# A change to a kernel

A Trainium2 kernel in raw Bass. Each change is traced through the code before it is run; then its result is given, and at the end why.

## The inputs

From the reference program:

~~~python
D_MODEL = 1024
BATCH = 1
SEQ = 1024
DEPTH = 1
DEC_BATCH = 8
DEC_SEQ = 4
PAST_LEN = 1024
PAGE_SIZE = 128
D_MIX = D_MODEL
D_A = D_MIX // 2
A_GROUPS = 8
A_GDIM = D_A // A_GROUPS
CHUNK = 128
D_B = D_MIX - D_A
NSA_HEADS = 8
HEAD_DIM = D_B // NSA_HEADS
NSA_KV_HEADS = 2
HPG = NSA_HEADS // NSA_KV_HEADS
KV_DIM = NSA_KV_HEADS * HEAD_DIM
CMP_LEN = 32
CMP_STRIDE = 16
CMP_HID = 2 * HEAD_DIM
SEL_BLOCK = 64
SEL_TOP = 16
WINDOW = 512
QBLOCK = 128
REL_BUCKETS = 32
REL_MAX_DIST = 128
MEM_LEN = 256
XA_HEADS = 4
XA_HEAD_DIM = D_MODEL // XA_HEADS
D_FF = 2816
CONV_W = 3
D_IN = 2 * D_A + D_B + 6 * KV_DIM + 3 * NSA_HEADS
NORM_EPS = 1e-6
NEG_INF = -1e30
FORCE_BONUS = 1e4
kernel_name = 'nsa_gmlp_hybrid_step'
~~~

The reference program's inputs, by name, type and shape:

~~~text
x_prompt: float32 [1, 1024, 1024]
x_sample: float32 [8, 4, 1024]
mem_prompt: float32 [1, 256, 1024]
cache_cmp_k: float32 [1, 80, 128, 2, 64]
cache_cmp_v: float32 [1, 80, 128, 2, 64]
cache_sel_k: float32 [1, 80, 128, 2, 64]
cache_sel_v: float32 [1, 80, 128, 2, 64]
cache_win_k: float32 [1, 8, 512, 2, 64]
cache_win_v: float32 [1, 8, 512, 2, 64]
cache_mem_k: float32 [1, 8, 256, 4, 256]
cache_mem_v: float32 [1, 8, 256, 4, 256]
state_conv: float32 [1, 8, 2, 2816]
page_table: int32 [8, 8]
g_mix: float32 [1, 1024]
w_in: float32 [1, 1024, 2328]
w_s: float32 [1, 8, 128, 128]
b_s: float32 [1, 8, 128]
ln_v_g: float32 [1, 512]
ln_v_b: float32 [1, 512]
w_cmp1_k: float32 [1, 32, 64, 128]
b_cmp1_k: float32 [1, 128]
w_cmp2_k: float32 [1, 128, 64]
b_cmp2_k: float32 [1, 64]
pe_cmp_k: float32 [1, 32, 64]
w_cmp1_v: float32 [1, 32, 64, 128]
b_cmp1_v: float32 [1, 128]
w_cmp2_v: float32 [1, 128, 64]
b_cmp2_v: float32 [1, 64]
pe_cmp_v: float32 [1, 32, 64]
rel_bias: float32 [32, 8]
g_a: float32 [1, 512]
g_b: float32 [1, 512]
w_o: float32 [1, 1024, 1024]
g_xa: float32 [1, 1024]
g_mem: float32 [1, 1024]
w_xq: float32 [1, 1024, 1024]
w_mk: float32 [1, 1024, 1024]
w_mv: float32 [1, 1024, 1024]
w_xo: float32 [1, 1024, 1024]
g_ffn: float32 [1, 1024]
w_up: float32 [1, 1024, 2816]
w_gate: float32 [1, 1024, 2816]
conv_w: float32 [1, 3, 2816]
conv_b: float32 [1, 2816]
w_down: float32 [1, 2816, 1024]
g_final: float32 [1024]
~~~

## The kernel

This version passes the check below. Parts that the changes do not touch are left out, as marked.

~~~python
import math
from contextlib import ExitStack
import numpy as np
import concourse.bass as bass
from concourse import mybir
F32 = mybir.dt.float32
F32R = mybir.dt.float32r
I32 = mybir.dt.int32
ALU = mybir.AluOpType
ACT = mybir.ActivationFunctionType
AX = mybir.AxisListType
P = 128
D = 1024
# ... lines 14 to 16 left out
T = SEQ + NS * TS
# ... lines 18 to 33 left out
FF = 2816
FC = FF // P
# ... lines 36 to 60 left out
    def __init__(self, nc, K, tag, x, gain, pieces, sq, root, bank, adds=3, chunks=KD):
        S = K.sem
        self.chunks, self.halves = chunks, chunks // 4
        self.nc, self.K, self.x, self.gain, self.pieces, self.sq, self.r, self.bank, self.adds = \
            nc, K, x, gain, pieces, sq, root, bank, adds
        self.squared, self.summed, self.total, self.std = (S(f"{tag}_{n}") for n in ("squares", "sums", "total", "std"))
# ... lines 67 to 93 left out
    def root(self, act, p, free=None):
# ... lines 95 to 113 left out
def gather(sp, K, half, name, first=0, count=NS // 2):
# ... lines 115 to 133 left out
def mixer_parts(nc):
    WR = TMW - 2 * DA
    with ExitStack() as mem:
        sb = lambda name, shape, side="left": mem.enter_context(nc.sbuf_tensor(name, shape, F32R, side=side))
# ... lines 138 to 148 left out
def output_parts(nc):
    with ExitStack() as mem:
        sb = lambda name, shape: mem.enter_context(nc.sbuf_tensor(name, shape, F32R))
        x3_high, x3_low = sb("out_x_high", [P, 4, T]), sb("out_x_low", [P, 4, T])
        sb("out_pad", [P, O_VT - 8 * T])
        w_high, w_low = sb("out_w_high", [P, 2, D]), sb("out_w_low", [P, 2, D])
    with ExitStack() as mem:
        mem.enter_context(nc.sbuf_tensor("first_pad", [P, 2 * KD * T], F32))
        first = mem.enter_context(nc.sbuf_tensor("first_xo", [P, 2, D], F32))
    return x3_high, x3_low, w_high, w_low, first
def mixer_inputs(nc, K, I, O):
# ... lines 160 to 191 left out
    f_high, f_low, done, taken, u_made = S("fm_w_high"), S("fm_w_low"), S("fm_product"), S("fm_taken"), S("u_made")
    oh_came, product, rows, stored = S("bias_came"), S("bias_product"), S("bias_rows"), S("bias_dram")
    cuts = [(a, min(a + 512, L)) for a in range(0, L, 512)]
    def landing(i):
# ... lines 196 to 563 left out
def compress_phase(nc, K, I, O):
# ... lines 565 to 573 left out
    first, hidden, second, out, biased = S("cmp_first"), S("cmp_hidden"), S("cmp_second"), S("cmp_out"), S("cmp_bias")
# ... lines 575 to 577 left out
    ones, sums = c[:, 168:169], [c[:, 320 + P * v:320 + P * (v + 1)] for v in range(2)]
# ... lines 579 to 717 left out
def sample_attention(nc, K, I):
# ... lines 719 to 733 left out
    came_c, zeroed, prep = K.sample_came, S("sa_zeroed"), S("sa_prep")
    pb, bias_done, scores, taken = S("sa_bias_product"), S("sa_bias"), S("sa_scores"), S("sa_scores_taken")
# ... lines 736 to 926 left out
def prompt_attention(nc, K, I):
    S = K.sem
    ar = K.big[:, O_HT:BIG]
    first = K.first_strips
# ... lines 931 to 940 left out
    turned, copied, pv, o_taken = S("pa_turned"), S("pa_turned_taken"), S("pa_pv"), S("pa_o_taken")
# ... lines 942 to 1113 left out
def mix_output(nc, K, I, O, mkt, mv, qx):
    S = K.sem
    M, FM = K.top[:, O_M:O_FM], K.top[:, O_FM:O_VT]
    in_high, in_low = K.mix_parts[0], K.mix_parts[1]
    x3_high, x3_low, w_high, w_low = K.out_parts[:4]
    xg = K.memory
    landing = [FM[:, 6336 + D * u:6336 + D * (u + 1)] for u in range(2)]
# ... lines 1121 to 1140 left out
    squared, summed, total, std, inverted = S("xa_squares"), S("xa_sums"), S("xa_total"), S("xa_std"), S("xa_inverted")
# ... lines 1142 to 1154 left out
    with nc.Block() as block:
# ... lines 1156 to 1175 left out
        def _(act):
# ... lines 1177 to 1188 left out
            def x_square(c):
# ... lines 1190 to 1192 left out
                nc.scalar.activation(x_sq[c % 2] if c else acc, K.XT[:, c, :], ACT.Square).then_inc(squared, 1)
            for s in range(STEPS + 2):
# ... lines 1195 to 1198 left out
                if s >= 2:
# ... lines 1200 to 1202 left out
                    nc.scalar.activation(in_high[:, k:k + 4, a:b], x[:, :, a:b], ACT.Copy).then_inc(ht_high, 1)
# ... lines 1204 to 1222 left out
            for p, (a, b) in enumerate(PIECES):
                act.wait_ge(total, p + 1)
# ... lines 1225 to 1228 left out
        def _(dve):
            def low_weights(n):
# ... lines 1231 to 1233 left out
                nc.vector.tensor_tensor(w_low[:, n % 2], landing[n % 2], w_high[:, n % 2], ALU.subtract).then_inc(w_made, 1)
            def x_lows(c):
                h, l = x_part(c)
                dve.wait_ge(x_high, c + 1)
                nc.vector.scalar_tensor_tensor(l, K.XT[:, c, :], K.gains[:, 2, c:c + 1], h, ALU.mult, ALU.subtract).then_inc(x_low, 1)
# ... lines 1239 to 1244 left out
            for s in range(STEPS + 2):
# ... lines 1246 to 1250 left out
                if s >= 2:
# ... lines 1252 to 1254 left out
                    nc.vector.tensor_tensor(in_low[:, k:k + 4, a:b], x[:, :, a:b], in_high[:, k:k + 4, a:b], ALU.subtract).then_inc(ht_low, 1)
# ... lines 1256 to 1264 left out
            for c in range(KD):
                for x, (a, b) in enumerate(PIECES):
                    dve.wait_ge(wo_done, 3 * c + x + 1)
                    nc.vector.tensor_tensor(K.XT[:, c, a:b], K.bank[BANKS[c % 2][x]][:, 0:b - a], K.XT[:, c, a:b], ALU.add).then_inc(added, 1)
# ... lines 1269 to 1290 left out
        def _(pe):
# ... lines 1292 to 1345 left out
            def spread(p):
# ... lines 1347 to 1350 left out
                nc.tensor.matmul(K.bank[4 + p % 2][:, 0:b - a], K.ones[:, :], acc[:, a:b], start=True, stop=True).then_inc(total, 1)
# ... lines 1352 to 1372 left out
class CrossSample:
    def __init__(self, K):
# ... lines 1375 to 1378 left out
        after = [slot(top, o) for o in (0, 2048, O_FM, O_FM + 2048)]
# ... lines 1380 to 1387 left out
        self.zeroed, self.q_ready = S("xs_zeroed"), S("xs_q")
# ... lines 1389 to 1392 left out
def cross_prompt(nc, K, I, qx, mkt, mv, sample):
# ... lines 1394 to 1400 left out
    turned, taken, pv, o_taken, vch = S("xp_turned"), S("xp_turned_taken"), S("xp_pv"), S("xp_o_taken"), S("xp_dve")
    with nc.Block() as block:
# ... lines 1403 to 1409 left out
        def _(pool):
            nc.gpsimd.memset(sample.qbd, 0.0).then_inc(sample.zeroed, 1)
        @block.tensor
        def _(pe):
# ... lines 1414 to 1422 left out
            def turn(t):
                pe.wait_ge(probs, t + 1)
                for b in range(2):
                    if t:
                        pe.wait_ge(taken, 2 * (t - 1) + b + 1)
# ... lines 1428 to 1431 left out
            def out(t):
                for b in range(2):
                    pe.wait_ge(taken, 2 * t + b + 1)
# ... lines 1435 to 1453 left out
        def _(dve):
# ... lines 1455 to 1471 left out
            dve.wait_ge(sample.zeroed, 1)
# ... lines 1473 to 1475 left out
            for t in range(n):
                for b in range(2):
# ... lines 1478 to 1480 left out
                    nc.vector.tensor_copy(pt[t % 2][:, 4 * b:4 * b + 4, :],
                                          K.bank[4 + b][:, :].rearrange("p (b n) -> p b n", b=4)).then_inc(taken, 1)
# ... lines 1483 to 1487 left out
        def _(act):
# ... lines 1489 to 1497 left out
            def out(t):
                for b in range(2):
                    act.wait_ge(pv, 2 * t + b + 1)
                    nc.scalar.activation(K.HT[:, 4 * b:4 * b + 4, t * P:(t + 1) * P],
                                         K.bank[6 + b][:, :].rearrange("p (c n) -> p c n", c=4), ACT.Copy).then_inc(o_taken, 1)
# ... lines 1503 to 1510 left out
def cross_sample(nc, K, I, sample, landing, w_came):
# ... lines 1512 to 1515 left out
    neg, exps, probs, turned, taken = S("xs_negmax"), S("xs_exp"), S("xs_probs"), S("xs_turned"), S("xs_turned_taken")
# ... lines 1517 to 1519 left out
    with nc.Block() as block:
        @block.sync
        def _(sp):
# ... lines 1523 to 1535 left out
            for c in range(2):
                sp.dma_start(landing[c], I["w_xo"][c]).then_inc(w_came[c], 16)
        @block.tensor
        def _(pe):
            pe.wait_ge(sample.q_ready, KD)
            for half in range(2):
# ... lines 1542 to 1556 left out
                pe.wait_ge(taken, half + 1)
# ... lines 1558 to 1572 left out
        def _(dve):
            link = Chain(dve, vch)
            def lows(first, last):
                for c in range(first, last):
                    dve.wait_ge(parted, c + 1)
                    nc.vector.tensor_tensor(low[:, c, 0:SEQ], K.HT[:, c, 0:SEQ], high[:, c, 0:SEQ], ALU.subtract)
            for half in range(2):
# ... lines 1580 to 1586 left out
                nc.vector.tensor_copy(pt, K.bank[1][:, 0:2 * P].rearrange("p (m r) -> p m r", m=2)).then_inc(taken, 1)
# ... lines 1588 to 1597 left out
        def _(act):
            for half in range(2):
# ... lines 1600 to 1604 left out
                for c in range(4 * half, 4 * half + 4):
                    nc.scalar.activation(high[:, c, 0:SEQ], K.HT[:, c, 0:SEQ], ACT.Copy).then_inc(parted, 1)
HALF, QUART = T // 2, T // 4
BLK = 4 * P
# ... lines 1609 to 1616 stand in the diff
    with ExitStack() as shown:
        b_plain = shown.enter_context(nc.sbuf_tensor("ff_in_plain", [P, KD * T], F32))
    high, low = sb("ff_in_high", [P, KD, T], F32R), sb("ff_in_low", [P, KD, T], F32R)
    landing = sb("ff_weights", [P, 2, D])
    mid = sb("ff_row", [P, 2704])
    w_high = sb("ff_weights_high", [P, 2, D], F32R)
    w_low = sb("ff_weights_low", [P, 2, D], F32R, side="right")
    state = sb("ff_state", [P, FC * 16], side="right")
    with ExitStack() as shown:
        t_plain = shown.enter_context(nc.sbuf_tensor("ff_sums_plain", [P, 4, 4, HALF], F32, side="right"))
        acts_plain = shown.enter_context(nc.sbuf_tensor("ff_acts_plain", [P, KD * T], F32, side="right"))
    t_low = sb("ff_sums_low", [P, 4, 4, HALF], F32R, side="right")
    t_high = sb("ff_sums_high", [P, 4, 4, HALF], F32R, side="right")
# ... lines 1630 to 1634 left out
    ext = mid[:, 0:1074]
    rows = [mid[:, 1074:1074 + T], x[:, 5120 + 2 * T:5120 + 3 * T]]
    root = [K.x_tail[:, 256:256 + HALF], mid[:, 2130:2130 + HALF]]
    co = mid[:, 2660:2704].rearrange("p (c n) -> p c n", c=FC)
    prev = state[:, 0:FC * 16].rearrange("p (c n) -> p c n", c=FC)
    cwb = K.x_tail[:, 800:800 + FC * 4].rearrange("p (c n) -> p c n", c=FC)
    es = ext[:, 1026:1074].rearrange("p (n q) -> p n q", n=NS)
    XR = t_plain[:, :, :, :].rearrange("p i k n -> p (i k n)").rearrange("p (c n) -> p c n", c=KD)
    flat = lambda a: a.rearrange("p k n -> p (k n)")
    th_flat = t_high[:, :, :, :].rearrange("p i k n -> p (i k n)")
# ... lines 1645 to 1648 left out
    for of, plain in ((th_flat, acts_plain), (high_flat, b_plain)):
        by = lambda a, o: a[:, o:o + 4 * T].rearrange("p (c n) -> p c n", c=4)
        acts.append((by(of, 0), by(of, 4 * T), by(plain, 4 * T)))
# ... lines 1652 to 1655 left out
    squared, summed, total, std, inverted = S("ffn_squares"), S("ffn_sums"), S("ffn_total"), S("ffn_std"), S("ffn_inverted")
    spilled, x_scaled = [S(f"ff_x_spilled{i}") for i in range(2)], S("ff_x_scaled")
    XB = KD // 2
    BANKS = [(0, 1, 2), (5, 6, 7)]
    w_split, low_done = ([S(f"ff_{s}_{y}") for s in ("up", "gate")] for y in ("high", "low"))
    t_sum, t_split, t_made, t_made_pool = S("ff_t_sum"), S("ff_t_high"), S("ff_t_low"), S("ff_t_low_pool")
    block_sum, block_high, block_low = S("ff_block_sum"), S("ff_block_high"), S("ff_block_low")
    small, zeroed = S("ff_small_came"), S("ff_zeroed")
    ended, copied, taken = S("ff_products"), S("ff_partial_copied"), S("ff_products_taken")
    scaled_up, conv_done, gelu_done, vch = S("ff_up_scaled"), S("ff_conv_done"), S("ff_gelu"), S("ff_dve")
    act_made, act_kept = S("ff_act"), [S(f"ff_act_kept{i}") for i in range(2)]
# ... lines 1667 to 1678 left out
    CL_ = FC - 1
    def slot_of(j):
        if j < 4:
            at = slice(BLK * (j % 2), BLK * (j % 2) + BLK)
            return w_high[:, j // 2, at], w_low[:, j // 2, at]
        o = 2 * BLK * (j - 4)
        return early[:, o:o + BLK], early[:, o + BLK:o + 2 * BLK]
    def moving(j):
        if j in (3, 2, 4, 5):
            i = {4: 0, 2: 1, 3: 2, 5: 3}[j]
            return t_high[:, i], t_low[:, i]
# ... lines 1690 to 1703 stand in the diff
        if b >= 40:
            o = 2 * BLK * (b - 40)
            return low_flat[:, o:o + BLK], low_flat[:, o + BLK:o + 2 * BLK]
        return slot_of(RING[b % 7])
    parts = [(p, c, c + (4 if p < E else 2)) for p in range(E + 1) for c in range(0, KD, 4 if p < E else 2)]
    LOADS = [(0, 0, 8)] + [(g, h, 4) for g in range(1, 6) for h in range(2)]
    with nc.Block() as block:
        @block.sync
        def _(sp):
            def spill(c):
                if c >= 2:
                    sp.wait_ge(x_scaled, c - 1)
                sp.wait_ge(added, 3 * (c + 1))
                sp.dma_start(K.x_dram[:, c, :], K.XT[:, c, :]).then_inc(spilled[c % 2], 16)
            def up_gate(c):
# ... lines 1719 to 1726 stand in the diff
                    sp.dma_start(landing[:, s], I[name][c]).then_inc(came[s], 16)
            def keep(c):
                sp.wait_ge(act_made, c + 1)
                sp.dma_start(K.acts_dram[c], rows[c % 2]).then_inc(act_kept[c % 2], 16)
            def load_acts(g):
# ... lines 1732 to 1734 left out
                if g == 1:
                    sp.wait_ge(ended, END1)
                elif g > 1:
                    sp.wait_ge(down_done, TILE * (g - 1))
                for c in range(a, b):
                    sp.wait_ge(act_kept[c % 2], 16 * (c // 2 + 1))
                    sp.dma_start(acts[g % 2][2][:, c - a, :], K.acts_dram[c]).then_inc(a_came[c - a], 16)
            def load_down(n):
                g, h, blocks = LOADS[n]
# ... lines 1744 to 1750 stand in the diff
                sp.wait_ge(low_done[n % 2], n // 2)
                sp.dma_start(landing[:, n % 2], I["w_xo"][n]).then_inc(came[n % 2], 16)
            for c in range(KD):
                n = c + 4
                if n < KD + 2:
                    sp.wait_ge(low_done[n % 2], n // 2)
                    of = I["w_xo"][n] if n < KD else I[("w_up", "w_gate")[n - KD]][0]
                    sp.dma_start(landing[:, n % 2], of).then_inc(came[n % 2], 16)
# ... lines 1759 to 1762 left out
            for c in range(1, CL_):
                up_gate(c + 1)
                keep(c - 1)
            for i in range(2):
                sp.wait_ge(spilled[i], 16 * XB)
            sp.wait_ge(ended, 2 + block_at(CL_ - 1, 6))
# ... lines 1769 to 1772 left out
            keep(CL_ - 1)
            load_acts(1)
            load_down(1)
            sp.wait_ge(conv_done, FC)
            sp.dma_start(O["conv_p"], co).then_inc(K.out_sem, 16)
            sp.dma_start(O["conv_s"], prev).then_inc(K.out_sem, 16)
            keep(CL_)
# ... lines 1780 to 1784 left out
            for n, (p, c, e) in enumerate(parts):
# ... lines 1786 to 1790 left out
        def _(pool):
            def first(s):
                pool.wait_ge(w_split[s], XB + 1)
                nc.gpsimd.tensor_tensor(w_low[:, s], landing[:, s], w_high[:, s], ALU.subtract).then_inc(low_done[s], 1)
            def t_part(n, i):
                pool.wait_ge(t_split, n)
                nc.gpsimd.tensor_tensor(t_low[:, i], t_plain[:, i], t_high[:, i], ALU.subtract).then_inc(t_made_pool, 1)
            def blocks(c):
                for j in range(7):
                    h, l = slot_of(j)
                    of = {0: landing[:, 0, 0:BLK], 1: landing[:, 0, BLK:D], 2: temp[1], 3: temp[2], 4: temp[0],
# ... lines 1802 to 1819 stand in the diff
                h, l = down_block(b)
                o = w * (b if g == 0 else b % 4)
                pool.wait_ge(d_split, b + 1)
                nc.gpsimd.tensor_tensor(l[:, 0:w], flat(landing[:, :, :])[:, o:o + w], h[:, 0:w], ALU.subtract).then_inc(d_low, 1)
        @block.tensor
        def _(pe):
            def plain(s, q, of, ks=range(KD)):
                a, b = ENDS[q]
                for k in ks:
                    ws = slice(k * P, (k + 1) * P)
                    for n, (wt, h) in enumerate(((w_high, high), (w_high, low), (w_low, high))):
                        last = nc.tensor.matmul(K.bank[of][:, 0:QUART], wt[:, s, ws], h[:, k, a:b],
                                                start=k + n == 0, stop=k == KD - 1 and n == 2)
                return last
            def product(c, j):
# ... lines 1835 to 1837 left out
                pe.wait_ge(block_low, block_at(c, j))
                for q in range(2):
                    for k in range(4):
                        ws = slice(k * P, (k + 1) * P)
                        for m, (wt, xs) in enumerate(((wh, xh), (wh, xl), (wl, xh))):
                            last = nc.tensor.matmul(K.bank[2 * slot + q][:, 0:QUART], wt[:, ws], xs[:, k, q * QUART:(q + 1) * QUART],
                                                    start=opens and k + m == 0, stop=k == 3 and m == 2,
# ... lines 1845 to 1873 stand in the diff
                product(c, 6)
            def down_tile(bank, piece, o, g, b):
                lo, hi = piece
# ... lines 1877 to 1879 left out
                for c in range(n):
                    ws = slice(c * P, (c + 1) * P)
                    for m, (wt, xs) in enumerate(((wh, ah), (wl, ah), (wh, al))):
# ... lines 1883 to 1885 left out
            def terms(bank, slot, p, k, xh, xl):
                a, b = PIECES[p]
                ws = slice(k * P, (k + 1) * P)
                for m, (wt, h) in enumerate(((w_high, xh), (w_high, xl), (w_low, xh))):
# ... lines 1890 to 1902 left out
            pe.wait_ge(low_done[0], XB + 1)
            pe.wait_ge(added, 3 * (KD - 1))
            for k in range(KD):
                pe.wait_ge(low_made, k + 1)
                for q in range(4):
                    last = plain(0, q, q, (k,))
            last.then_inc(ended, 1)
            pe.wait_ge(added, PRODUCTS)
            pe.wait_ge(summed, KD - 1)
            for q, (a, b) in enumerate(ENDS):
                nc.tensor.matmul(K.bank[4 + q][:, 0:QUART], K.ones[:, :], acc[:, a:b], start=True, stop=True).then_inc(total, 1)
            pe.wait_ge(low_done[1], XB + 1)
            for q in range(4):
# ... lines 1916 to 1925 stand in the diff
            last.then_inc(ended, 1)
            pe.wait_ge(block_low, block_at(CL_, 1))
            pe.wait_ge(taken, takes(CL_ - 1, 4))
# ... lines 1929 to 1935 stand in the diff
                    pe.wait_ge(d_low, 8 * g + o + 1)
                    for p in range(3):
                        n = g * TILE + o * 3 + p
                        if n == 4:
                            pe.wait_ge(act_made, FC)
# ... lines 1941 to 1943 left out
            pe.wait_ge(a_low, FC)
# ... lines 1945 to 1955 left out
            for n, c in enumerate((0, 4, 5, 6, 7)):
# ... lines 1957 to 1959 left out
            last.then_inc(norm.total, 1)
        @block.scalar
        def _(act):
            def weights(s):
                act.wait_ge(came[s], 16 * XB + 16)
                nc.scalar.activation(w_high[:, s], landing[:, s], ACT.Copy).then_inc(w_split[s], 1)
            def xo_weights(n):
                act.wait_ge(came[n % 2], 16 * (n // 2 + 1))
                nc.scalar.activation(w_high[:, n % 2], (first_xo if n < 2 else landing)[:, n % 2], ACT.Copy).then_inc(w_split[n % 2], 1)
            def scale(c):
                act.wait_ge(low_made, c + 1)
                act.wait_ge(spilled[c % 2], 16 * (c // 2 + 1))
                nc.scalar.activation(K.XT[:, c, :], K.XT[:, c, :], ACT.Copy, scale=K.gains[:, 4, c:c + 1]).then_inc(x_scaled, 1)
            def block_part(c, j):
                h, _ = slot_of(j)
                of = {0: landing[:, 0, 0:BLK], 1: landing[:, 0, BLK:D], 2: temp[1], 3: temp[2], 4: temp[0],
                      5: landing[:, 1, BLK:D], 6: temp[1]}[j]
# ... lines 1977 to 1992 stand in the diff
                nc.scalar.activation(rows[c % 2], rows[c % 2], ACT.Gelu_apprx_tanh).then_inc(gelu_done, 1)
            def down_weights(b):
                g = b // 8
# ... lines 1996 to 1998 left out
                if b < 3:
                    act.wait_ge(ended, 2 + block_at(CL_ - 1, 6))
                elif b < 7 or b == 40:
                    act.wait_ge(ended, END1)
                elif b < 40:
                    act.wait_ge(down_done, 3 * (b - 6))
                o = w * (b if g == 0 else b % 4)
                nc.scalar.activation(down_block(b)[0][:, 0:w], flat(landing[:, :, :])[:, o:o + w], ACT.Copy).then_inc(d_split, 1)
            def act_part(g):
                a, b = GROUPS_DOWN[g]
                for c in range(a, b):
                    act.wait_ge(a_came[c - a], 16 * (g + 1 if c - a < 2 else g))
                    nc.scalar.activation(acts[g % 2][0][:, c - a, :], acts[g % 2][2][:, c - a, :], ACT.Copy).then_inc(a_split, 1)
            xo_weights(0)
            nc.scalar.activation(xo_high[:, :, SEQ:T], K.HT[:, :, SEQ:T], ACT.Copy).then_inc(sample_high, 1)
            xo_weights(1)
            for c in range(KD):
# ... lines 2016 to 2021 left out
                if c > 1:
                    act.wait_ge(summed, c - 1)
                nc.scalar.activation(x_sq if c else acc, K.XT[:, c, :], ACT.Square).then_inc(squared, 1)
# ... lines 2025 to 2059 stand in the diff
                down_weights(b)
            gelu(CL_)
            for b in range(3, 8):
                down_weights(b)
# ... lines 2064 to 2067 left out
            for p, (a, b) in enumerate(ENDS[:E]):
# ... lines 2069 to 2073 left out
            act.wait_ge(norm.total, E)
# ... lines 2075 to 2079 left out
        def _(dve):
# ... lines 2081 to 2085 left out
            def xo_weights(n):
                dve.wait_ge(w_split[n % 2], n // 2 + 1)
                nc.vector.tensor_tensor(w_low[:, n % 2], (first_xo if n < 2 else landing)[:, n % 2], w_high[:, n % 2], ALU.subtract).then_inc(low_done[n % 2], 1)
            def low_part(c):
                dve.wait_ge(high_made, c + 1)
                nc.vector.scalar_tensor_tensor(low[:, c, :], K.XT[:, c, :], K.gains[:, 4, c:c + 1], high[:, c, :],
                                               ALU.mult, ALU.subtract).then_inc(low_made, 1)
            def t_part(n, i):
                dve.wait_ge(t_split, n)
                nc.vector.tensor_tensor(t_low[:, i], t_plain[:, i], t_high[:, i], ALU.subtract).then_inc(t_made, 1)
            def scale_up(c, second, of):
                if second:
                    nc.vector.tensor_tensor(ext[:, 2 + HALF:2 + SEQ], of[:, 0:SEQ - HALF], root[1][:, 0:SEQ - HALF], ALU.mult)
                    nc.vector.tensor_tensor(es[:, :, 2:6], of[:, SEQ - HALF:HALF].rearrange("p (n q) -> p n q", n=NS),
                                            root[1][:, SEQ - HALF:HALF].rearrange("p (n q) -> p n q", n=NS), ALU.mult).then_inc(scaled_up, 1)
                else:
                    nc.vector.tensor_tensor(ext[:, 2:2 + HALF], of, root[0], ALU.mult).then_inc(scaled_up, 1)
            def conv(c):
# ... lines 2104 to 2109 left out
                nc.vector.tensor_scalar(ct[:, 0:SEQ], ext[:, 0:SEQ], wt[0], wt[3], ALU.mult, ALU.add)
                link(nc.vector.tensor_scalar(cs, es[:, :, 0:4], wt[0], wt[3], ALU.mult, ALU.add))
                nc.vector.scalar_tensor_tensor(ct[:, 0:SEQ], ext[:, 1:SEQ + 1], wt[1], ct[:, 0:SEQ], ALU.mult, ALU.add)
                link(nc.vector.scalar_tensor_tensor(cs, es[:, :, 1:5], wt[1], cs, ALU.mult, ALU.add))
                nc.vector.tensor_copy(co[:, c, 0:2], ext[:, SEQ:SEQ + 2])
                nc.vector.tensor_copy(old, es[:, :, 4:6])
                nc.vector.scalar_tensor_tensor(ct[:, 0:SEQ], ext[:, 2:SEQ + 2], wt[2], ct[:, 0:SEQ], ALU.mult, ALU.add)
# ... lines 2117 to 2119 left out
            def gate(c, of=None):
                ct = rows[c % 2]
                dve.wait_ge(gelu_done, c + 1)
                for h in range(2):
                    last = nc.vector.tensor_tensor(ct[:, HALF * h:HALF * (h + 1)], ct[:, HALF * h:HALF * (h + 1)], root[h], ALU.mult)
# ... lines 2125 to 2134 stand in the diff
                    if h == 0:
                        nc.vector.tensor_tensor(two(ext[:, 2:2 + HALF]), slots[0], two(root[0]), ALU.mult).then_inc(taken, 1)
                    else:
                        nc.vector.tensor_tensor(ext[:, 2 + HALF:2 + HALF + QUART], K.bank[2][:, 0:QUART], root[1][:, 0:QUART], ALU.mult)
                        m = SEQ - HALF - QUART
# ... lines 2140 to 2149 stand in the diff
                dve.wait_ge(gelu_done, c + 1)
# ... lines 2151 to 2161 stand in the diff
                up1, up2, g1, g2 = landing[:, 0, 0:BLK], landing[:, 0, BLK:D], landing[:, 1, 0:BLK], landing[:, 1, BLK:D]
# ... lines 2163 to 2186 stand in the diff
                dve.wait_ge(ended, 2 + block_at(c, 4))
                dve.wait_ge(taken, takes(c, 1))
                nc.vector.tensor_tensor(two(gates[:, HALF:T]), slots[3], two(gates[:, HALF:T]), ALU.add).then_inc(taken, 1)
            def gate_first(c):
                dve.wait_ge(ended, 2 + block_at(c, 5))
                nc.vector.tensor_tensor(two(gates[:, 0:HALF]), slots[2], two(x2), ALU.add).then_inc(taken, 1)
            def second_up(c):
                dve.wait_ge(ended, 2 + block_at(c, 6))
# ... lines 2195 to 2201 stand in the diff
            nc.vector.tensor_tensor(xo_low[:, :, SEQ:T], K.HT[:, :, SEQ:T], xo_high[:, :, SEQ:T], ALU.subtract).then_inc(sample_low, 1)
            xo_weights(1)
            for c in range(KD):
                for p, (a, b) in enumerate(PIECES):
                    dve.wait_ge(xo_done, 3 * c + p + 1)
                    nc.vector.tensor_tensor(K.XT[:, c, a:b], K.bank[BANKS[c % 2][p]][:, 0:b - a], K.XT[:, c, a:b], ALU.add).then_inc(added, 1)
# ... lines 2208 to 2215 left out
            A, B = slice(0, HALF), slice(HALF, T)
            dve.wait_ge(x_scaled, 4)
            nc.vector.tensor_tensor(t_plain[:, 0], K.XT[:, 0:4, B], K.XT[:, 0:4, A], ALU.subtract).then_inc(t_sum, 1)
            dve.wait_ge(x_scaled, KD)
# ... lines 2220 to 2227 stand in the diff
            dve.wait_ge(inverted, 2)
# ... lines 2229 to 2254 stand in the diff
                a, b = GROUPS_DOWN[g]
                for c in range(a, b):
                    dve.wait_ge(a_split, c + 1)
                    nc.vector.tensor_tensor(acts[g % 2][1][:, c - a, :], acts[g % 2][2][:, c - a, :], acts[g % 2][0][:, c - a, :],
                                            ALU.subtract).then_inc(a_low, 1)
            act_part(0)
            plain_chunk(CL_)
            plain_gate(CL_)
# ... lines 2263 to 2283 left out
            for p, (a, b) in enumerate(ENDS):
# ... lines 2285 to 2305 left out
def program(nc, I, O):
    ctx = ExitStack()
    with ctx:
        K = Places()
        K.n_out, K.page_regs = 0, None
        first_part, K.sems = ExitStack(), []
# ... lines 2312 to 2314 left out
        K.sem = phase_sem
        sb = lambda name, shape, dt=F32: ctx.enter_context(nc.sbuf_tensor(name, shape, dt))
        K.ident = sb("ident", [P, P])
        K.ones = sb("ones", [P, P])
        K.gains = sb("gains", [P, 6, KD])
        K.GT = sb("gates_by_token", [P, TILES, 3 * H])
        K.GS = sb("gates_by_head", [P, H, TILES - 1, 3])
        K.stat = sb("stat", [P, 3, 3 * TILES])
        K.eps = sb("eps", [P, 1])
        K.rtok = K.stat[:, 0, 2 * TILES:3 * TILES]
        K.table = sb("table", [BUCKETS + 1, H])
        K.page_table = sb("pages", [1, NS * NPAGE], I32)
        K.n_pool = I["pool_sel"].shape[0]
        x_place, big_place, top_place = ExitStack(), ExitStack(), ExitStack()
        K.mix_parts = mixer_parts(nc)
        K.out_parts = output_parts(nc)
        x = x_place.enter_context(nc.sbuf_tensor("x", [P, TILES * D], F32, side="right"))
        K.big = big_place.enter_context(nc.sbuf_tensor("big", [P, BIG], F32, side="right"))
        K.top = top_place.enter_context(nc.sbuf_tensor("top", [P, TOP], F32))
        K.ps = ctx.enter_context(nc.psum_tensor("ps", [P, 8 * 512], F32))
        K.bank = [K.ps[:, 512 * b:512 * (b + 1)] for b in range(8)]
        K.XT = x[:, 0:KD * T].rearrange("p (c n) -> p c n", c=KD)
        K.HT = K.big[:, O_HT:O_W].rearrange("p (k n) -> p k n", k=KD)
        K.x_all = x
        K.U = K.top[:, O_M:O_M + 4 * T].rearrange("p (c n) -> p c n", c=4)
        K.V = K.top[:, O_M + TILES * DA:O_FM].rearrange("p (t n) -> p t n", t=TILES)
        K.BT = K.top[:, O_M + TILES * DA:O_M + TILES * DA + 4 * T].rearrange("p (c n) -> p c n", c=4)
        K.FM = K.top[:, O_FM:O_VT].rearrange("p (c n) -> p c n", c=8)
        K.VT = K.top[:, O_VT:O_TMP].rearrange("p (t n) -> p t n", t=TILES)
        cp = K.top[:, O_CP:TOP]
        K.KCP, K.VCP = cp[:, 0:63], cp[:, 64:192]
        K.KCS = cp[:, 192:696].rearrange("p (n c) -> p n c", n=NS)
        K.VCS = cp[:, 696:1720].rearrange("p (n c) -> p n c", n=NS)
        K.vec_dram = nc.dram_tensor("bias_rows", [H, VECS + VECW], F32).ap()
        K.x_dram = nc.dram_tensor("residual_kept", [P, KD, T], F32).ap()
        K.acts_dram = nc.dram_tensor("activations_kept", [FC, P, T], F32).ap()
        K.gates_dram = nc.dram_tensor("sample_gates", [SROWS, 3 * H], F32).ap()
        K.out_sem, K.gates_sem, K.wtm_sem, K.gating_sem, K.x_came = (
            ctx.enter_context(nc.semaphore(name)) for name in
            ("outputs_written", "gates_in_dram", "token_major_weights", "gating_operands", "x_came_again"))
        K.slots = [x[:, 0:8192], K.big[:, O_HT:O_HT + 8192]]
        K.slots_came = [K.sem(f"pages_half{i}") for i in range(2)]
# ... lines 2357 to 2359 left out
        K.sample_small = (e[:, 0:128], e[:, 128:256], e[:, 256:384].rearrange("p (h n) -> p h n", h=2), e[:, 384:401],
                          e[:, 402:406], e[:, 408:416], e[:, 416:422].rearrange("p (h b) -> p h b", h=2), e[:, 424:438])
        K.cmp_small = ([c[:, 64 * v:64 * (v + 1)] for v in range(2)], [c[:, 128 + 16 * v:144 + 16 * v] for v in range(2)],
                       c[:, 160:162], c[:, 162:163], c[:, 192:320], c[:, 164:166])
        K.cmp_came = K.sem("compress_operands")
        K.cmp_w1 = [a.rearrange("p (q h) -> p q h", h=P) for a in (t, K.big[:, O_HT + 10240:O_HT + 12288])]
        K.cmp_w1_came = [K.sem(f"cmp_w{v}_came") for v in range(2)]
        K.sample_came = K.sem("sample_operands")
        K.sample_o = K.big[:, BIG - 256:BIG].rearrange("p (h n) -> p h n", h=2)
        K.memory = K.top[:, O_FM + 4 * T:O_FM + 4 * T + KD * MEM].rearrange("p (c n) -> p c n", c=KD)
        K.memory_std = x[:, KD * T:KD * T + MEM]
        K.mem_first, K.mem_first_came = K.big[:, BIG - D:BIG], ctx.enter_context(nc.semaphore("mem_first_came"))
        K.first_strips = ([x[:, STRS * g:STRS * (g + 1)] for g in range(2)],
                          [x[:, 2 * STRS + STRW * g:2 * STRS + STRW * (g + 1)] for g in range(2)], K.sem("pa_strip0"))
        K.pools = {"cmp": I["pool_cmp"], "sel": I["pool_sel"]}
        K.windows = [(K.V[:, 0:4, :], K.V[:, 4:8, :]),
                     tuple(K.big[:, O_HT + 8192 + 2048 * i:O_HT + 10240 + 2048 * i].rearrange("p (n t) -> p n t", n=4) for i in range(2))]
        K.windows_came = [K.sem(f"windows{i}") for i in range(2)]
# ... lines 2378 to 2409 left out
        landing = [K.out_parts[4][:, c] for c in range(2)]
        w_came = [K.sem(f"ff_{x}_came") for x in ("up", "gate")]
        cross_prompt(nc, K, I, qx, mkt, mv, sample)
        cross_sample(nc, K, I, sample, landing, w_came)
# ... lines 2414 to 2460 left out
def kernel(**inputs):
# ... lines 2462 to 2470 left out
    down = x["w_down"][0].reshape(FC, P, KD, P)
    L = {
# ... lines 2473 to 2506 left out
        "conv_prev": x["state_conv"][0].transpose(2, 0, 1).reshape(FC, P, NS * 2).transpose(1, 0, 2),
# ... lines 2508 to 2543 left out
~~~

## The check

Each version is built for the chip and then run in the instruction-level simulator with its race detector on. The run must end, and the outputs must be finite and agree with the reference within bounds. A version can fail by a data race, a semaphore race, a deadlock, NaN or inf, wrong values, a read of memory that it has not written, or a refusal by the build. The simulator fills memory that was never written with NaN and refuses most reads of bytes that still belong to an earlier tile. The race detector takes semaphore waits and drains, with what follows from them, as order. Queue order serves between TensorE's matmuls and transposes, except in the row-tile case below; on another engine it does not order a compute instruction's write after an earlier compute instruction's read, whatever the distance. It also counts as data races, when nothing orders them, two engines on one PSUM bank and 32-partition quadrant, reads included; two matmuls from different row tiles of one tiling mode into one bank and quadrant; and two Pool instructions in which different Q7 cores both read or both write the same 16 partitions, the cores being counted from each operand's start partition. A wait on an engine's compute instruction covers its earlier compute instructions. Most reads of SBUF or PSUM bytes last written under another tensor's name are refused, padding included.

## Change 1, to the kernel above

~~~diff
--- before.py
+++ after.py
@@ -1609,8 +1609,11 @@
 STEPS = [(0, True), (1, True), (0, False), (2, True), (3, True), (2, False), (3, False)]
 GROUPS_DOWN = [(0, 2), (2, 6), (6, 10), (10, 14), (14, 18), (18, 22)]
 ENDS = [(x, x + T // 4) for x in range(0, T, T // 4)]
+F0 = 2
 def block_at(c, j):
-    return 7 * (c - 1) + j + 1
+    return 2 * (c - 1) + j + 1 if c < F0 else 2 * (F0 - 1) + 7 * (c - F0) + j + 1
+def ended_at(c, j):
+    return j + 1 if c == 0 else 2 + block_at(c, j)
 def cross_output_and_ffn(nc, K, I, O, came, mem):
     S = K.sem
     sb = lambda name, shape, dt=F32, **side: mem.enter_context(nc.sbuf_tensor(name, shape, dt, **side))
@@ -1690,14 +1693,15 @@
         k, n = {0: (0, 0), 1: (4, 0), 6: (4, HALF)}[j]
         return high[:, k:k + 4, n:n + HALF], low[:, k:k + 4, n:n + HALF]
     def free(c, j):
-        if c == 1:
-            return 2 if j in (2, 3) else 1
+        if c < F0:
+            return ended_at(c - 1, j)
+        if c == F0:
+            return ended_at(F0 - 1, 1 if j in (2, 3) else 0)
         if c < CL_:
-            return 2 + block_at(c - 1, j)
-        return 2 + block_at(CL_ - 1, 1 if j == 0 else 3)
+            return ended_at(c - 1, j)
+        return ended_at(CL_ - 1, 1 if j == 0 else 3)
     def takes(c, i):
-        return 3 + 5 * (c - 1) + i + 1
-    TAKEN_UP = takes(CL_, 1)
+        return 3 * c + i + 1 if c < F0 else 3 * F0 + 5 * (c - F0) + i + 1
     END1 = 2 + block_at(CL_, 1)
     RING = (4, 5, 6, 0, 1, 2, 3)
     def down_block(b):
@@ -1719,8 +1723,10 @@
                 for s, name in enumerate(("w_up", "w_gate")):
                     if c == 1:
                         sp.wait_ge(low_done[s], XB + 1)
+                    elif c <= F0:
+                        sp.wait_ge(block_low, block_at(c - 1, s))
                     elif s == 0:
-                        sp.wait_ge(block_sum, 4 * (c - 1))
+                        sp.wait_ge(block_sum, 4 * (c - F0))
                         sp.wait_ge(block_low, block_at(c - 1, 1))
                     else:
                         sp.wait_ge(block_low, block_at(c - 1, 5))
@@ -1744,7 +1750,7 @@
                 if n:
                     sp.wait_ge(d_low, 8 + 4 * (n - 1))
                 else:
-                    sp.wait_ge(block_low, 7 * (FC - 2) + 2)
+                    sp.wait_ge(block_low, block_at(CL_, 1))
                 src = I["w_down0"] if g == 0 else I["w_down"][g - 1][:, 2048 * h:2048 * h + 2048]
                 sp.dma_start(flat(landing[:, :, :]), src).then_inc(d_came, 16)
             for n in range(2, 4):
@@ -1802,18 +1808,22 @@
                           5: landing[:, 1, BLK:D], 6: temp[1]}[j]
                     pool.wait_ge(block_high, block_at(c, j))
                     nc.gpsimd.tensor_tensor(l, of, h, ALU.subtract).then_inc(block_low, 1)
+            def plain(c, s):
+                pool.wait_ge(block_high, block_at(c, s))
+                nc.gpsimd.tensor_tensor(w_low[:, s], landing[:, s], w_high[:, s], ALU.subtract).then_inc(block_low, 1)
             first(0)
             first(1)
+            pool.wait_ge(total, 4)
+            nc.gpsimd.memset(ext[:, 0:2], 0.0).then_inc(zeroed, 1)
+            plain(1, 0)
             pool.wait_ge(t_sum, 3)
             t_part(1, 0)
-            pool.wait_ge(total, 4)
-            nc.gpsimd.memset(ext[:, 0:2], 0.0).then_inc(zeroed, 1)
+            plain(1, 1)
             t_part(4, 3)
-            for c in range(1, CL_):
+            for c in range(F0, CL_):
                 blocks(c)
             for s in range(2):
-                pool.wait_ge(block_high, block_at(CL_, s))
-                nc.gpsimd.tensor_tensor(w_low[:, s], landing[:, s], w_high[:, s], ALU.subtract).then_inc(block_low, 1)
+                plain(CL_, s)
             for b in range(48):
                 g = b // 8
                 w = P * (2 if g == 0 else 4)
@@ -1845,29 +1855,29 @@
                                                     skip_group_check=not opens)
                 last.then_inc(ended, 1)
             def chunk(c):
-                if c == 1:
-                    pe.wait_ge(taken, 1)
+                if c == F0:
+                    pe.wait_ge(taken, takes(c - 1, 0))
                 else:
-                    pe.wait_ge(copied, 2 * (c - 1))
+                    pe.wait_ge(copied, 2 * (c - F0))
                 product(c, 0)
-                pe.wait_ge(taken, 2 if c == 1 else takes(c - 1, 0))
+                pe.wait_ge(taken, takes(c - 1, 1 if c == F0 else 0))
                 product(c, 1)
-                pe.wait_ge(copied, 2 * c - 1)
-                if c == 1:
+                pe.wait_ge(copied, 2 * (c - F0) + 1)
+                if c == F0:
                     pe.wait_ge(t_made, 1)
                 product(c, 2)
-                pe.wait_ge(taken, 3 if c == 1 else takes(c - 1, 3))
-                if c == 1:
+                pe.wait_ge(taken, takes(c - 1, 2 if c == F0 else 3))
+                if c == F0:
                     pe.wait_ge(t_made, 2)
                 product(c, 3)
-                if c > 1:
+                if c > F0:
                     pe.wait_ge(taken, takes(c - 1, 4))
                 else:
-                    pe.wait_ge(act_made, 1)
+                    pe.wait_ge(act_made, F0)
                     pe.wait_ge(t_made_pool, 1)
                 product(c, 4)
                 pe.wait_ge(taken, takes(c, 1))
-                if c == 1:
+                if c == F0:
                     pe.wait_ge(t_made_pool, 2)
                 product(c, 5)
                 pe.wait_ge(taken, takes(c, 2))
@@ -1916,10 +1926,22 @@
                 pe.wait_ge(std, q + 1)
                 last = plain(1, q, 4 + q)
             last.then_inc(ended, 1)
-            for c in range(1, CL_):
+            for c in range(1, F0):
+                pe.wait_ge(block_low, block_at(c, 0))
+                for q in range(4):
+                    if q % 2 == 0:
+                        pe.wait_ge(taken, takes(c - 1, q // 2))
+                    last = plain(0, q, q)
+                last.then_inc(ended, 1)
+                pe.wait_ge(block_low, block_at(c, 1))
+                pe.wait_ge(act_made, c)
+                for q in range(4):
+                    last = plain(1, q, 4 + q)
+                last.then_inc(ended, 1)
+            for c in range(F0, CL_):
                 chunk(c)
             pe.wait_ge(block_low, block_at(CL_, 0))
-            pe.wait_ge(copied, 2 * (CL_ - 1))
+            pe.wait_ge(copied, 2 * (CL_ - F0))
             pe.wait_ge(taken, takes(CL_ - 1, 0))
             for q in range(4):
                 last = plain(0, q, q)
@@ -1929,7 +1951,7 @@
             for q in range(4):
                 last = plain(1, q, 4 + q)
             last.then_inc(ended, 1)
-            pe.wait_ge(taken, TAKEN_UP)
+            pe.wait_ge(taken, takes(CL_, 1))
             for g in range(5):
                 pe.wait_ge(a_low, GROUPS_DOWN[g][1])
                 for o in range(KD):
@@ -1977,16 +1999,23 @@
                 if j in (0, 1, 5):
                     act.wait_ge(came[j // 5], 16 * (XB + c + 1))
                 else:
-                    act.wait_ge(block_sum, 4 * (c - 1) + {4: 1, 2: 2, 3: 3, 6: 4}[j])
+                    act.wait_ge(block_sum, 4 * (c - F0) + {4: 1, 2: 2, 3: 3, 6: 4}[j])
                 act.wait_ge(ended, free(c, j))
                 nc.scalar.activation(h, of, ACT.Copy).then_inc(block_high, 1)
+            def plain_weights(c, s):
+                act.wait_ge(came[s], 16 * (XB + c + 1))
+                act.wait_ge(ended, free(c, s))
+                nc.scalar.activation(w_high[:, s], landing[:, s], ACT.Copy).then_inc(block_high, 1)
+            def t_part(i):
+                act.wait_ge(t_sum, (1, 3, 2, 4)[i])
+                nc.scalar.activation(t_high[:, i], t_plain[:, i], ACT.Copy).then_inc(t_split, 1)
             def partial(c, i):
                 act.wait_ge(ended, 2 + block_at(c, 2 * i))
                 if i == 0:
-                    if c > 1:
-                        act.wait_ge(scaled_up, 2 * c - 3)
-                elif c > 1:
-                    act.wait_ge(scaled_up, 2 * c - 2)
+                    if c > F0:
+                        act.wait_ge(scaled_up, 2 * (c - F0) - 1)
+                elif c > F0:
+                    act.wait_ge(scaled_up, 2 * (c - F0))
                 nc.scalar.activation(two(x1 if i == 0 else x2), slots[0], ACT.Copy).then_inc(copied, 1)
             def gelu(c):
                 act.wait_ge(conv_done, c + 1)
@@ -2025,35 +2054,39 @@
                 nc.scalar.activation(high[:, c, :], K.XT[:, c, :], ACT.Copy, scale=K.gains[:, 4, c:c + 1]).then_inc(high_made, 1)
                 if c:
                     scale(c - 1)
-            act.wait_ge(t_sum, 1)
-            nc.scalar.activation(t_high[:, 0], t_plain[:, 0], ACT.Copy).then_inc(t_split, 1)
+            t_part(0)
             scale(KD - 1)
-            for n, i in enumerate((2, 1, 3)):
-                act.wait_ge(t_sum, n + 2)
-                nc.scalar.activation(t_high[:, i], t_plain[:, i], ACT.Copy).then_inc(t_split, 1)
             for q, (a, b) in enumerate(ENDS):
                 act.wait_ge(total, q + 1)
                 nc.scalar.activation(root[q // 2][:, (q % 2) * QUART:(q % 2 + 1) * QUART], K.bank[4 + q][:, 0:QUART], ACT.Sqrt,
                                      bias=K.eps[:, 0:1], scale=1.0 / D).then_inc(std, 1)
-            block_part(1, 0)
-            block_part(1, 1)
+            plain_weights(1, 0)
+            t_part(2)
+            t_part(1)
+            plain_weights(1, 1)
             gelu(0)
+            t_part(3)
+            block_part(F0, 0)
+            block_part(F0, 1)
+            gelu(1)
             for j in range(2, 6):
-                block_part(1, j)
-            for c in range(1, CL_):
+                block_part(F0, j)
+            for c in range(F0, CL_):
                 block_part(c, 6)
                 partial(c, 0)
-                if c > 1:
+                if c > F0:
                     gelu(c - 1)
+                if c + 1 < CL_:
+                    block_part(c + 1, 0)
+                    block_part(c + 1, 1)
+                else:
+                    plain_weights(CL_, 0)
                 partial(c, 1)
                 if c + 1 < CL_:
-                    for j in range(6):
+                    for j in range(2, 6):
                         block_part(c + 1, j)
                 else:
-                    for s in range(2):
-                        act.wait_ge(came[s], 16 * (XB + CL_ + 1))
-                        act.wait_ge(ended, free(CL_, s))
-                        nc.scalar.activation(w_high[:, s], landing[:, s], ACT.Copy).then_inc(block_high, 1)
+                    plain_weights(CL_, 1)
             gelu(CL_ - 1)
             act_part(0)
             for b in range(3):
@@ -2125,10 +2158,9 @@
                 link(last)
                 nc.vector.tensor_tensor(ct, ct, gates, ALU.mult).then_inc(act_made, 1)
             def plain_chunk(c):
-                first = 0 if c == 0 else block_at(c, 0) + 1
                 ct = rows[c % 2]
                 before(c)
-                dve.wait_ge(ended, first + 1)
+                dve.wait_ge(ended, ended_at(c, 0))
                 for h in range(2):
                     o = HALF * h
                     n = HALF if h == 0 else SEQ - HALF
@@ -2140,10 +2172,7 @@
                         nc.vector.tensor_tensor(ext[:, 2 + HALF + QUART:2 + SEQ], K.bank[3][:, 0:m], root[1][:, QUART:QUART + m], ALU.mult)
                         nc.vector.tensor_tensor(es[:, :, 2:6], K.bank[3][:, m:QUART].rearrange("p (n q) -> p n q", n=NS),
                                                 root[1][:, QUART + m:HALF].rearrange("p (n q) -> p n q", n=NS), ALU.mult).then_inc(taken, 1)
-                if c == 0:
-                    dve.wait_ge(taken, 2)
-                else:
-                    dve.wait_ge(taken, TAKEN_UP)
+                dve.wait_ge(taken, takes(c, 1))
                 conv(c)
             def plain_gate(c):
                 ct = rows[c % 2]
@@ -2151,11 +2180,11 @@
                 for h in range(2):
                     last = nc.vector.tensor_tensor(ct[:, HALF * h:HALF * (h + 1)], ct[:, HALF * h:HALF * (h + 1)], root[h], ALU.mult)
                 link(last)
-                dve.wait_ge(ended, 2 if c == 0 else END1)
+                dve.wait_ge(ended, ended_at(c, 1))
                 for h in range(2):
                     a = ct[:, HALF * h:HALF * (h + 1)]
                     last = nc.vector.tensor_tensor(two(a), two(a), slots[2 + h], ALU.mult)
-                    if c == 0 and h == 0:
+                    if c < F0 and h == 0:
                         last.then_inc(taken, 1)
                 last.then_inc(act_made, 1)
             def sums(c, which):
@@ -2163,24 +2192,26 @@
                 if which == 0:
                     for s in range(2):
                         dve.wait_ge(came[s], 16 * (XB + c + 1))
-                    if c > 1:
+                    if c > F0:
                         dve.wait_ge(block_low, block_at(c - 1, 6))
                     nc.vector.tensor_tensor(temp[0], g1, g2, ALU.add).then_inc(block_sum, 1)
-                    dve.wait_ge(block_sum, 4 * (c - 1) + 1)
+                elif which == 1:
+                    dve.wait_ge(block_sum, 4 * (c - F0) + 1)
                     nc.vector.tensor_tensor(temp[1], temp[0], up1, ALU.subtract).then_inc(block_sum, 1)
+                elif which == 2:
                     nc.vector.tensor_tensor(temp[2], up1, g1, ALU.subtract).then_inc(block_sum, 1)
                 else:
                     dve.wait_ge(block_low, block_at(c, 2))
                     nc.vector.tensor_tensor(temp[1], up2, temp[1], ALU.subtract).then_inc(block_sum, 1)
             def first_up(c):
                 dve.wait_ge(ended, 2 + block_at(c, 1))
-                dve.wait_ge(copied, 2 * c - 1)
+                dve.wait_ge(copied, 2 * (c - F0) + 1)
                 nc.vector.tensor_tensor(two(x1), slots[1], two(x1), ALU.add).then_inc(taken, 1)
                 dve.wait_ge(taken, takes(c, 0))
                 scale_up(c, 0, x1)
             def gate_third(c):
                 dve.wait_ge(ended, 2 + block_at(c, 3))
-                dve.wait_ge(copied, 2 * c)
+                dve.wait_ge(copied, 2 * (c - F0) + 2)
                 dve.wait_ge(act_made, c)
                 nc.vector.tensor_tensor(two(gates[:, HALF:T]), slots[2], two(x2), ALU.add).then_inc(taken, 1)
             def gate_second(c):
@@ -2195,7 +2226,7 @@
                 nc.vector.tensor_tensor(two(x2), slots[3], two(x2), ALU.add).then_inc(taken, 1)
                 dve.wait_ge(taken, takes(c, 4))
                 scale_up(c, 1, x2)
-                dve.wait_ge(scaled_up, 2 * c)
+                dve.wait_ge(scaled_up, 2 * (c - F0) + 2)
                 conv(c)
             xo_weights(0)
             dve.wait_ge(sample_high, 1)
@@ -2220,8 +2251,6 @@
             nc.vector.tensor_tensor(t_plain[:, 2], K.XT[:, 4:8, B], K.XT[:, 0:4, B], ALU.subtract).then_inc(t_sum, 1)
             dve.wait_ge(t_sum, 1)
             nc.vector.tensor_tensor(t_plain[:, 1], K.XT[:, 4:8, B], t_plain[:, 0], ALU.subtract).then_inc(t_sum, 1)
-            dve.wait_ge(t_sum, 3)
-            nc.vector.tensor_tensor(t_plain[:, 3], K.XT[:, 4:8, A], t_plain[:, 1], ALU.subtract).then_inc(t_sum, 1)
             dve.wait_ge(std, 4)
             for h in range(2):
                 nc.vector.reciprocal(root[h], root[h]).then_inc(inverted, 1)
@@ -2229,26 +2258,36 @@
             dve.wait_ge(small, 32)
             dve.wait_ge(zeroed, 1)
             plain_chunk(0)
+            dve.wait_ge(t_sum, 3)
+            nc.vector.tensor_tensor(t_plain[:, 3], K.XT[:, 4:8, A], t_plain[:, 1], ALU.subtract).then_inc(t_sum, 1)
+            plain_gate(0)
             dve.wait_ge(t_sum, 4)
             t_part(3, 1)
             t_part(2, 2)
-            sums(1, 0)
-            plain_gate(0)
-            sums(1, 1)
-            for c in range(1, CL_):
-                if c > 1:
+            plain_chunk(1)
+            for i in range(3):
+                sums(F0, i)
+            plain_gate(1)
+            sums(F0, 3)
+            for c in range(F0, CL_):
+                more = c + 1 < CL_
+                if c > F0:
                     second_up(c - 1)
                 before(c)
                 first_up(c)
-                if c > 1:
+                if c > F0:
                     gate(c - 1)
-                if c + 1 < CL_:
+                if more:
                     sums(c + 1, 0)
                 gate_third(c)
-                if c + 1 < CL_:
+                if more:
                     sums(c + 1, 1)
                 gate_second(c)
+                if more:
+                    sums(c + 1, 2)
                 gate_first(c)
+                if more:
+                    sums(c + 1, 3)
             second_up(CL_ - 1)
             gate(CL_ - 1)
             def act_part(g):
~~~

### Trace

**1. Hunks.**
- Constants: `F0 = 2`, new `block_at`, `ended_at`. Chunk 1 becomes a plain chunk with 2 products instead of 7. FC = 22, `CL_` = 21.
- `free`, `takes`: thresholds on `ended` and `taken`; `TAKEN_UP` goes.
- SP `up_gate`, `load_down`: waits on `block_low`, `block_sum`.
- Pool: `plain(c, s)` writes `w_low[:, s]`; the memset of `ext` moves before `t_part(1, 0)`.
- PE: `chunk` rebased on F0; plain loop for chunk 1 into banks 0-3 and 4-7.
- ACT: `plain_weights`, `t_part`, new order; blocks 0 and 1 of the next chunk move before `partial(c, 1)`.
- DVE: `plain_chunk`/`plain_gate` generalised, `sums` cut in four, `t_plain[:, 3]` moved behind `plain_chunk(0)`.

**2. Counts.** `block_at(1, 0..1)` = 1, 2; `block_at(2, 0..6)` = 3..9; `block_at(20, 6)` = 135; `block_at(21, 0..1)` = 136, 137. ACT increments `block_high` in the order (1,0), (1,1), (2,0), (2,1), (2,2..5), (2,6), (3,0)..., and Pool follows that order. `ended`: chunk 0 gives 1, 2; chunk 1 gives 3, 4; chunk 2 gives 5..11; END1 = 2 + 137 = 139 = 2 + 2 + 133 + 2. `taken`: plain chunks 0 and 1 give 3 each (two in `plain_chunk`, one from `c < F0 and h == 0`), so chunk 1 is 4, 5, 6 and chunk 2 is 7..11. Then 6 + 5*19 = 101, and `takes(21, 1)` = 103, met by the two of `plain_chunk(21)`. `copied` is 38 after chunks 2..20, as `2 * (CL_ - F0)` asks. `block_sum` is 76, as `up_gate(21)` asks. All agree.

**3. Weights of chunk 1.** Could ACT overwrite `w_high[:, 0]` too early? `plain_weights(1, 0)` waits `came[0]` at 16*(4+2) = 96, and that DMA was issued after `low_done[s]` at `XB + 1`, so Pool's read in `first` is over. It also waits `ended` 1, the up product of chunk 0. For s = 1 it waits `ended` 2. Pool writes `w_low` after `block_high`, hence after the same products. PE reads after `block_low` 1 and 2. `up_gate(2)` refills `landing` after `block_low` 1 and 2; chunk 1 has no `sums`, so ACT and Pool are its only readers. For chunk 2, `free(2, j)` is 3 for w_high's first half (j = 0, 1) and 4 for j = 2, 3, matching `slot_of`.

**4. PSUM.** Chunk 1's up product waits `taken` 1 before banks 0, 1 and `taken` 2 before banks 2, 3; these are `plain_chunk(0)`'s reads of `slots[0]` and of banks 2, 3. Its gate product waits `act_made` 1, after both reads of `slots[2 + h]`. Chunk 2: product 0 waits 4, product 1 waits 5, product 3 waits 6, product 4 waits `act_made` 2: again chunk 1's four read pairs. The slot table in `product` is left out, but the waits keep the roles they had for chunk 0 against chunk 1.

**5. The t sums.** `t_low` is allocated where `t_plain` stood, so a low part destroys its plain. `t_plain[:, 3]` reads `t_plain[:, 1]`, now later. Does anything write `t_low[:, 1]` before it? Only DVE's `t_part(3, 1)`, behind `dve.wait_ge(t_sum, 4)`. `t_plain[:, 0]` is read for the third sum, and Pool keeps `pool.wait_ge(t_sum, 3)`. ACT's table (1, 3, 2, 4)[i] matches the order 0, 2, 1, 3 of the sums, and its issue order 0, 2, 1, 3 matches `t_split` 1, 2, 3, 4 as awaited. `t_made` 1 is still i = 1, used by product 2.

**6. Reuse of XT.** `rows[1]` starts at 5120 + 2T in `x`, apparently inside XT; `t_plain[:, 3]` reads XT chunks 4-7 later than before. A DVE write is not ordered after an earlier DVE read by the queue. `plain_chunk(0)` uses `rows[0]` and `ext` in `mid`. `plain_chunk(1)`, the first writer of `rows[1]`, follows the wait for `t_sum` 4. The definitions of `temp`, `early`, `x1`, `x2` are left out; if they lie there too, DVE's `sums(2, ...)` follow that wait, and ACT's blocks 2..6 and partials follow `block_sum` 2, which carries it.

**7. `ext` between chunks.** `plain_chunk(1)` rewrites `ext` and `es` after `conv(0)` read them. `plain_gate(0)` stands between and waits `gelu_done` 1, which ACT raises after `conv_done` 1. For chunk 2, `plain_gate(1)` waits `gelu_done` 2 likewise. The memset's move drops `t_sum` 3 before it but keeps `total` 4, which carries the ones products that read `acc`.

**8. `sums` split.** Sum 1 waits sum 0. Sum 3 rewrites `temp[1]` after `block_low` (c, 2), which carries `block_sum` of sum 1 and both readers. Sum 0 of the next chunk waits `block_low` (c, 6), so every earlier reader of the three temps is over. For c = F0 there are none. `up_gate(3)` waits `block_sum` 4 before landing[0] and then `block_low` 8 before landing[1], so sum 2's read of g1 is covered too.

**9. Deadlock, start.** ACT: `plain_weights(1, 0)` needs `ended` 1; `t_part` 2, 1 need `t_sum` 3; `plain_weights(1, 1)` needs `ended` 2, which needs `std` 4, already issued. `gelu(0)` needs `conv_done` 1, from DVE after `zeroed`, which Pool now gives before any t part. `t_part(3)` needs `t_sum` 4, issued after `plain_chunk(0)` and before `plain_gate(0)`. `block_part(2, 0)` needs `came` 112 and `ended` 3; `gelu(1)` needs `conv_done` 2, which needs only `ended` 3 and `t_split` 3. DVE's `sums(2, 0)` needs `up_gate(2)`, which needs `block_low` 2. `plain_gate(1)` needs `ended` 4; `sums(2, 3)` needs `block_low` 5, from ACT's block 2 after `gelu(1)`. No cycle.

**10. Deadlock, middle and end.** For c = 10, ACT's blocks (11, 0), (11, 1) before `partial(10, 1)` need `came[0]` of chunk 11 (`block_sum` 36, already given by `sums(10, 3)` in the trip before, and `block_low` (10, 1)) and `ended` of products (10, 0), (10, 1); product (10, 1) does not need `partial(10, 1)`. DVE's `sums(11, 0)` needs block (10, 6), issued at the top of ACT's trip; `sums(11, 3)` needs block (11, 2), which needs product (10, 2) and sum 1 only. Products (10, 5), (10, 6) need `gate_third` and `gate_second`, earlier on DVE. SP's `keep(9)` needs `gate(9)`, which precedes `sums(11, 0)`. At c = 20, `plain_weights(21, 0)` waits `ended_at(20, 1)` and `plain_weights(21, 1)` waits `ended_at(20, 3)`: the last readers of the two halves of `w_high`. `scaled_up` thresholds 2*(c-2)-1 and 2*(c-2) count from chunk 2, where `scale_up` first runs.

**11. Values.** Chunk 1 uses the same three-term product, scaling and conv as chunk 0, from the same `I[name][c]` layout that `landing` holds for blocks. The engines and operand kinds are those of chunk 0.

**12. Weighing.** No fault found. The riskiest access is the late `t_plain[:, 3]` with its XT and `t_plain[:, 1]` reads; `dve.wait_ge(t_sum, 4)` before the t parts and `plain_chunk(1)` closes it. What stays open are left-out lines (`before`, `conv`'s waits, the slot table). The forecast is a pass.

Verdict before the run: it passes the check (chance of passing: 86 in 100).

### Result

The version passed the check. It also gave the right result on a Trainium2 chip.

## Why change 1 passed

A near version deadlocked:

~~~text
DeadlockException: Deadlock detected!
simulate(): machine quiescent with 54 timeline(s) still parked — deadlock:
  core 0 I-10327: parked on SemWait { wait: SyncWait { sync_type: semaphore, id: 125, ant_name: Some("ff_down_high_made"), wait_mode: sem_ge_imm, wait_value: Some(1), wait_reg: None }, receive_overhead_ns: 35 }
  core 0 I-15099: parked on SemWait { wait: SyncWait { sync_type: semaphore, id: 124, ant_name: Some("ff_down_low_made"), wait_mode: sem_ge_imm, wait_value: Some(1), wait_reg: None }, receive_overhead_ns: 29 }
[cut]
~~~

From that version to this one:

~~~diff
--- before.py
+++ after.py
@@ -1751,5 +1751,5 @@
                     sp.wait_ge(d_low, 8 + 4 * (n - 1))
                 else:
-                    sp.wait_ge(block_low, 7 * (FC - 2) + 2)
+                    sp.wait_ge(block_low, block_at(CL_, 1))
                 src = I["w_down0"] if g == 0 else I["w_down"][g - 1][:, 2048 * h:2048 * h + 2048]
                 sp.dma_start(flat(landing[:, :, :]), src).then_inc(d_came, 16)
~~~

The easiest place to break was a count left in the old numbering. With 2 products instead of 7 for chunk 1, the code gives `block_low` exactly 2 + 7·19 + 2 = 137 increments: chunk 1, chunks 2 to 20, chunk 21. The first down-weight load waits for the last of them through `sp.wait_ge(block_low, block_at(CL_, 1))`, and `block_at(21, 1)` = 2 + 7·19 + 2 = 137, so the wait is met.

The near version kept `7 * (FC - 2) + 2` = 142, which is the old total (7·20 + 2). Its `block_low` stops at 137. SP therefore never issues `load_down(0)`, `d_came` never rises, and ACT's first `down_weights` has nothing to copy. Pool then stays on `pool.wait_ge(d_split, b + 1)` at 1 and PE on `pe.wait_ge(d_low, 8 * g + o + 1)` at 1.

The message shows two waits at value 1, on `ff_down_high_made` and `ff_down_low_made`. These are likely `d_split` and `d_low`, whose declarations are left out. That the machine stopped with 54 parked timelines comes from the message; the counts come from the code. The passing version also gave the right result on a chip. The near version on a chip: not run.

The trace in hindsight. The forecast was right. Step 2 decided it, giving `block_at(21, 0..1)` = 136, 137. It closed with "All agree" without comparing the `load_down` wait to 137, though step 1 lists that hunk, so the line that the near version broke went untested.

Step 9 is false in "needs only `ended` 3 and `t_split` 3": `conv_done` 2 also stands behind `gelu_done` 1, `zeroed` 1, `small` 32 and `t_sum` 4 on DVE.

Step 10 is false in "needs product (10, 2) and sum 1 only": ACT first passes `partial(10, 1)`, which waits `scaled_up` 16, and blocks (11, 0) and (11, 1).

Steps 4, 6 and 7 rested on left-out lines (the slot table, `temp`, `x1`, `acc`). The pass shows that no race was reported there.

To carry over. When a change alters how many increments one loop trip gives, recompute every wait on that semaphore against the new total, including literal formulas such as `7 * (FC - 2) + 2` that do not call the renumbered helper.
